# A change to a kernel

A Trainium2 kernel in Tile for eight cores. Each change is traced through the code before it is run; then its result is given, and at the end why.

## The inputs

From the reference program:

~~~python
D_MODEL = 1024
BATCH = 1
SEQ = 512
DEPTH = 2
GRID_W = 64
CTX_LEN = 256
HEAD_DIM = 64
N_Q_HEADS = 8
N_KV_HEADS = 2
Q_PER_KV = N_Q_HEADS // N_KV_HEADS
ATTN_WIDTH = N_Q_HEADS * HEAD_DIM
KV_WIDTH = N_KV_HEADS * HEAD_DIM
WINDOW = 128
BLOCK = 128
ROPE_BASE = 10000.0
POOL_WINDOWS = (2, 4, 8, 16)
POOL_GROUP = 64
POOL_WIDTH = POOL_GROUP * len(POOL_WINDOWS)
CONV_WIDTH = 256
CONV_K = 31
N_BRANCH = 3
SPLIT_POOL = POOL_WIDTH
SPLIT_Q = SPLIT_POOL + ATTN_WIDTH
SPLIT_K = SPLIT_Q + KV_WIDTH
SPLIT_V = SPLIT_K + KV_WIDTH
SPLIT_CONV = SPLIT_V + 2 * CONV_WIDTH
IN_WIDTH = SPLIT_CONV + N_BRANCH * D_MODEL
D_FF = 4 * D_MODEL
ALPHA = (2 * DEPTH) ** 0.25
BETA = (8 * DEPTH) ** -0.25
LN_EPS = 1e-5
NEG = -1e30
kernel_name = "hybrid_pool_swa_conformer_deepnorm_dit"
_drawn_inputs = setup_float32
def setup_float32(seed: int = 0) -> dict:
    key = jax.random.key(0)
    ks = jax.random.split(key, 32)
    f = jnp.float32
    D = D_MODEL
    def nrm(k, shape, s):
        return jax.random.normal(k, shape, f) * s
    return {
        "x": nrm(ks[0], (BATCH, SEQ, D), 1.0),
        "c": nrm(ks[1], (BATCH, D), 1.0),
        "ctx": nrm(ks[2], (BATCH, CTX_LEN, D), 1.0),
        "c_ctx": nrm(ks[3], (D,), 1.0),
        "w_mod": nrm(ks[4], (DEPTH, D, 6 * D), 0.5 * D ** -0.5),
        "b_mod": nrm(ks[5], (DEPTH, 6 * D), 0.02),
        "w_in": nrm(ks[6], (DEPTH, D, IN_WIDTH), D ** -0.5),
        "b_in": nrm(ks[7], (DEPTH, IN_WIDTH), 0.02),
        "pool_w": nrm(ks[8], (DEPTH, len(POOL_WINDOWS), POOL_GROUP, POOL_GROUP), POOL_GROUP ** -0.5),
        "pool_scale": 1.0 + nrm(ks[9], (DEPTH, POOL_WIDTH), 0.02),
        "w_pool_out": nrm(ks[10], (DEPTH, POOL_WIDTH, D), POOL_WIDTH ** -0.5),
        "attn_sink": nrm(ks[11], (DEPTH, N_Q_HEADS), 0.5),
        "w_attn_out": nrm(ks[12], (DEPTH, ATTN_WIDTH, D), ATTN_WIDTH ** -0.5),
        "conv_w": nrm(ks[13], (DEPTH, CONV_K, CONV_WIDTH), CONV_K ** -0.5),
        "conv_b": nrm(ks[14], (DEPTH, CONV_WIDTH), 0.02),
        "conv_ln_g": 1.0 + nrm(ks[15], (DEPTH, CONV_WIDTH), 0.02),
        "conv_ln_b": nrm(ks[16], (DEPTH, CONV_WIDTH), 0.02),
        "w_conv_out": nrm(ks[17], (DEPTH, CONV_WIDTH, D), CONV_WIDTH ** -0.5),
        "w_out": nrm(ks[18], (DEPTH, D, D), BETA * D ** -0.5),
        "ln1_g": 1.0 + nrm(ks[19], (DEPTH, D), 0.02),
        "ln1_b": nrm(ks[20], (DEPTH, D), 0.02),
        "w_mlp1": nrm(ks[21], (DEPTH, D, D_FF), D ** -0.5),
        "b_mlp1": nrm(ks[22], (DEPTH, D_FF), 0.02),
        "w_mlp2": nrm(ks[23], (DEPTH, D_FF, D), BETA * D_FF ** -0.5),
        "b_mlp2": nrm(ks[24], (DEPTH, D), 0.02),
        "ln2_g": 1.0 + nrm(ks[25], (DEPTH, D), 0.02),
        "ln2_b": nrm(ks[26], (DEPTH, D), 0.02),
    }
def setup_float32(seed=0):
    import zlib
    import numpy as np
    out = dict(_drawn_inputs(seed))
    spreads = {}
    factors = {'ctx': 8.0,
     'c_ctx': 4.197,
     'b_mod': 3.352,
     'b_in': 8.0,
     'pool_scale': 8.0,
     'attn_sink': 8.0,
     'w_attn_out': 2.76,
     'conv_b': 8.0,
     'conv_ln_g': 8.0,
     'conv_ln_b': 8.0,
     'b_mlp1': 8.0,
     'b_mlp2': 8.0}
    for name, (base, spread) in spreads.items():
        noise = np.random.default_rng([zlib.crc32(name.encode()), seed]).standard_normal(out[name].shape)
        drawn = base * np.exp(spread * noise) if base else spread * noise
        out[name] = __import__('jax').numpy.asarray(drawn.astype(out[name].dtype))
    for name, factor in factors.items():
        out[name] = (out[name] * factor).astype(out[name].dtype)
    return out
def setup_inputs():
    return {k: jnp.asarray(v).astype(jnp.bfloat16) for k, v in setup_float32(0).items()}
~~~

## The kernel

This version passes the check below. Parts that the changes do not touch are left out, as marked.

~~~python
import ml_dtypes
import numpy as np
from concourse import bass, mybir
BF = mybir.dt.bfloat16
F32 = mybir.dt.float32
AF = mybir.ActivationFunctionType
ALU = mybir.AluOpType
AX = mybir.AxisListType
RG = [list(range(8))]
ALPHA = 4.0 ** 0.25
EPS = 1e-5
NEG = -1e30
NG = 3
T = 256
f = 32
CTX = 2
NWARM = 6
def input_shard_spec():
    m = ("core_a", "core_b", "hbm")
    return {
        "w_mod": (None, m, None),
        "ctx": (None, m, None),
        "c": (None, m),
        "c_ctx": (m,),
        "w_mlp1": (None, None, m),
        "b_mlp1": (None, m),
        "w_mlp2": (None, m, None),
    }
def _tables():
    bf = ml_dtypes.bfloat16
    a = np.arange(128)
    ident = np.eye(128, dtype=np.float32)
    up = np.where(a[:, None] < a[None, :], NEG, 0.0).astype(np.float32)
    lo = np.where(a[:, None] > a[None, :], NEG, 0.0).astype(np.float32)
    swap = np.zeros((128, 128), np.float32)
    swap[a, a ^ 16] = 1.0
    mi = (a[:, None] % 64 == np.arange(64)[None, :]).astype(np.float32)
    gm = (a[:, None] // 32 == np.arange(4)[None, :]).astype(np.float32)
    cb = np.concatenate([ident, up, lo, swap, mi, gm], axis=1).astype(bf)
    t = np.arange(512)
    inv = 10000.0 ** (-np.arange(16, dtype=np.float64) / 16)
    d = np.arange(64)
    pos = np.where(d[:, None] < 32, (t // 64)[None, :], (t % 64)[None, :])
    ang = pos * inv[d % 16][:, None]
    sgn = np.where((d % 32) < 16, 1.0, -1.0)[:, None]
    cos = np.cos(ang)
    sin = np.sin(ang) * sgn
    rope = np.concatenate([np.concatenate([cos, cos], 0), np.concatenate([sin, sin], 0)], 1).astype(bf)
    icnt = np.zeros((8, 768), np.float32)
    taps = np.zeros((8, 2, 16), np.float32)
    for r in range(8):
        w = (2, 4, 8, 16)[r // 2]
        for off, L in ((0, 512), (512, 256)):
            tt = np.arange(L)
            lo_ = np.clip(tt - w // 2, 0, L)
            hi_ = np.clip(tt + w - w // 2, 0, L)
            icnt[r, off:off + L] = 1.0 / (hi_ - lo_)
        for s in range(15 - w // 2, 15 + w - w // 2):
            taps[r, s % 2, s // 2] = 1.0
    return cb, rope, icnt, taps.reshape(8, 32).astype(bf)
def v1(n):
    return .06 + n / 960
def v2(n):
    return .065 + n / 1920
def sc(n):
    return .095 + n / 1200
class Tok:
    __slots__ = ("t",)
    def __init__(self, t=0.0):
        self.t = t
class Ev:
    def __init__(self):
        self.tok = None
    def set(self, tok):
        self.tok = tok
TICK = 3.4133
T0 = 19.3
KINDS = ("qkv", "conv", "dwconv", "attn", "gates", "convnorm", "pool", "phase2", "mlp", "phase4")
PRIO = {}
# ... lines 80 to 93 left out
BIAS = 0.002
PRIO_X = {"modB": 21.9, "late": 29.1, "w0": 38.6, "w1": 30.6}
ORDER = [0, 1, 2]
LAT = {"PE": 0.2, "V": 0.14, "S": 0.16, "CD": 0.38, "D": 1.9, "P": 0.2}
class Sched:
    def __init__(self, banks):
        self.free_at = {"PE": 0.0, "V": 0.0, "S": 0.0, "D": 0.0, "P": 0.0}
        self.banks = [0.0] * banks
        self.threads = []
        self.n = 0
        self.cols = {}
        self.hot = {}
    def rate(self, i):
        if self.cols.get(i - 1, 0.0) < 3060:
            self.hot[i] = 0
            return 0.5
        self.hot[i] = self.hot.get(i - 1, 0) + 1
        return 1.0 if self.hot[i] == 1 else 0.8125
    def pe(self, t, work):
        while work > 1e-6:
            i = int(t / TICK + 1e-9)
            r = self.rate(i)
            w = min(work, ((i + 1) * TICK - t) * r)
            self.cols[i] = self.cols.get(i, 0.0) + w * 2200
            work -= w
            t = t + w / r + 1e-7
        return t
    def add(self, gen, prio):
        self.n += 1
        th = [prio, self.n, gen, None]
        self.threads.append(th)
        self.step(th, None)
    def step(self, th, val):
        try:
            th[3] = th[2].send(val)
        except StopIteration:
            th[3] = None
            self.threads.remove(th)
    def est(self, th):
        r = th[3]
        if isinstance(r, Ev):
            return None if r.tok is None else -1.0
        if r[0] == "ps":
            keep = 2 if th[2].__name__ in ("gates", "mlp") else 0
            if len(self.banks) <= keep:
# ... lines 139 to 149 left out
    def free(self, tok):
        self.banks.append(tok.t)
    def run(self):
        while self.threads:
# ... lines 154 to 172 left out
            r = th[3]
            if r[0] == "ps":
                self.banks.remove(min(self.banks))
                self.step(th, Tok(t))
            else:
                e, dur = r[0], r[1]
# ... lines 179 to 184 left out
                self.free_at["D" if e == "CD" else e] = end
                self.step(th, Tok(end + LAT[e]))
def kernel(tc, ins, outs):
    nc = tc.nc
# ... lines 189 to 192 left out
    icnt_d = nc.inline_tensor(icnt_np, name="tab_icnt")
    taps_d = nc.inline_tensor(taps_np, name="tab_taps")
    pid = nc.sync.partition_id()
    gpid = nc.gpsimd.partition_id()
    nc.scalar.preload_act_table_set("natural_log_exp_and_others")
    E = mybir.EngineType
    with tc.sbuf_pool(name="wp", bufs=1) as wp, tc.sbuf_pool(name="ap", bufs=1) as ap, \
            tc.sbuf_pool(name="tp", bufs=1) as tp, tc.psum_pool(name="pp", bufs=8) as pp:
        with tc.manual_schedule(engines={E.PE, E.DVE, E.Activation, E.SP}):
            _emit(tc, nc, ins, out, wp, ap, tp, pp, pid, gpid, cb_d, rope_d, icnt_d, taps_d)
def _emit(tc, nc, ins, out, wp, ap, tp, pp, pid, gpid, cb_d, rope_d, icnt_d, taps_d):
    V, S, PE, dma, gdma = nc.vector, nc.scalar, nc.tensor, nc.sync.dma_start, nc.gpsimd.dma_start
    sch = Sched(8)
    last_pe = [None]
    def mm(*a, **k):
        last_pe[0] = PE.matmul(*a, **k)
    def psum(dt=F32):
        n = 512 if dt == F32 else 1024
        t_ = pp.tile([128, n], dt, name="ps_f" if dt == F32 else "ps_b", tag="ps")
        return t_
    x = ins["x"][0]
    xt = ap.tile([96, 1024], BF, name="xt", tag="ff0")
    dma(out=xt[0:64, :], in_=x.rearrange("(g s) d -> g s d", g=2)[:, bass.ds(pid * 32, 32), :])
    sdma = S.dma_start
    c2 = wp.tile([2, 128], BF, name="c2")
    sdma(out=c2[0:1, :], in_=ins["c"][:, :])
    sdma(out=c2[1:2, :], in_=ins["c_ctx"][:].unsqueeze(0))
    sdma(out=xt[64:96, :], in_=ins["ctx"][0])
    cb = wp.tile([128, 580], BF, name="cb")
    sdma(out=cb[:, 0:128], in_=cb_d[:, 0:128])
# ... lines 223 to 225 left out
    def mod_pieces(l):
        t_ = wp.tile([128, 6144], BF, name=f"wmod{l}", tag="wmod")
        wmod[l] = t_
        src = ins["w_mod"][l]
        return [(lambda h=h: dma(out=t_[:, h * 1024:(h + 1) * 1024], in_=src[:, h * 1024:(h + 1) * 1024]), .79) for h in range(6)]
    def win_pieces(l):
        wi = wp.tile([128, 8, 672], BF, name=f"win{l}", tag="wmod" if l else "win0")
        win[l] = wi
        src = ins["w_in"][l].rearrange("(k p) c -> p k c", p=128)
        ps = [(0, 64, pid * 64 + 256, .73), (64, 64, (pid // 4) * 64 + 768, .73), (128, 64, (pid // 4) * 64 + 896, .73),
              (192, 32, pid * 32 + 1024, .45), (224, 32, pid * 32, .45), (256, 32, pid * 32 + 1280, .45)]
        r = [(lambda o=o, n=n, c=c: dma(out=wi[:, :, o:o + n], in_=src[:, :, bass.ds(c, n)]), d) for o, n, c, d in ps]
        for h in range(2):
            r.append((lambda h=h: dma(out=wi[:, h * 4:h * 4 + 4, 288:672], in_=src[:, h * 4:h * 4 + 4, bass.ds(pid * 384 + 1536, 384)]), 1.16))
        return r
    def wb_pieces(l):
        t_ = wp.tile([128, 8, 1024], BF, name=f"wb{l}", tag="wb")
        wb[l] = t_
        a = ins["w_attn_out"][l].rearrange("(r i p) n -> i r p n", i=4, p=16)
        c = ins["w_conv_out"][l].rearrange("(r i p) n -> i r p n", i=2, p=16)
        po = ins["w_pool_out"][l].rearrange("(k p) n -> p k n", p=128)
        r = [(lambda i=i: dma(out=t_[:, i, :], in_=a[i]), .79) for i in range(4)]
        r += [(lambda i=i: dma(out=t_[:, 4 + i, :], in_=c[i]), .79) for i in range(2)]
        r += [(lambda i=i: dma(out=t_[:, 6 + i, :], in_=po[:, i, :]), .79) for i in range(2)]
        return r
    def big_pieces(store, l, nm, src, K, n, step):
        t_ = wp.tile([128, K, n], BF, name=f"{nm}{l}", tag=nm)
        store[l] = t_
        s_ = src.rearrange("(k p) n -> p k n", p=128)
        return [(lambda h=h: dma(out=t_[:, h:h + step, :], in_=s_[:, h:h + step, :]), step * n * 256 / 334e3) for h in range(0, K, step)]
    win, wb, wo, w1, w2 = {}, {}, {}, {}, {}
    rA = wp.tile([32, 128], BF, name="rA")
    rB = wp.tile([105, 128], BF, name="rB")
    rM = wp.tile([96, 128], BF, name="rM")
    nc.gpsimd.memset(rA[:], 0.0)
    nc.gpsimd.memset(rB[96:105, :], 0.0)
    b = ins["b_in"]
    gdma(out=rM[:], in_=ins["b_mod"].rearrange("l (k p) -> (l k) p", p=128))
    gp4 = gpid // 4
    gdma(out=rA[18:20, 0:64], in_=b[:, bass.ds(gpid * 64 + 256, 64)])
    gdma(out=rA[18:20, 64:128], in_=b[:, bass.ds(gp4 * 64 + 768, 64)])
    gdma(out=rA[20:22, 0:32], in_=b[:, bass.ds(gpid * 32 + 1024, 32)])
    gdma(out=rA[20:22, 32:64], in_=b[:, bass.ds(gpid * 32, 32)])
    gdma(out=rA[24:26, 0:64], in_=b[:, bass.ds(gp4 * 64 + 896, 64)])
    skb = wp.tile([128, 2], BF, name="skb")
    taps = wp.tile([128, 2, 16], BF, name="taps")
    bd = wp.tile([128, 2, 2, 256], BF, name="bd")
    pw1 = wp.tile([128, 2, 2, 64], BF, name="pw1")
    def small_params(after):
        def gdma(**k):
            i_ = nc.gpsimd.dma_start(**k)
            tc.add_manual_dep(i_.ins, after.ins.name, mybir.DependencyInfo(mybir.DependencyClass.Sync, mybir.DependencyReason.DATA),
                              reason="after the first exchanges")
        gdma(out=rB[100:103, :], in_=b[1, bass.ds(gpid * 384 + 1536, 384)].rearrange("(k p) -> k p", p=128))
        gdma(out=rB[103:105, 64:96], in_=ins["conv_b"][:, bass.ds(gpid * 32, 32)])
        nc.gpsimd.memset(taps[:], 0.0)
        for s in range(2):
            for l in range(2):
                gdma(out=taps[s * 64:s * 64 + 32, l, 0:16 - s],
                     in_=ins["conv_w"][l][s:31:2, :].rearrange("t c -> c t")[bass.ds(gpid * 32, 32), :])
                if l == 0:
                    for l2 in range(2):
                        gdma(out=taps[s * 64 + 32:s * 64 + 64, l2, :],
                             in_=taps_d[bass.ds(gpid, 1), s * 16:(s + 1) * 16].to_broadcast([32, 16]))
        for l in range(2):
            gdma(out=skb[:, l:l + 1], in_=ins["attn_sink"][l][bass.ds(gpid, 1)].unsqueeze(0).to_broadcast([128, 1]))
        for q, nm in ((92, "conv_ln_g"), (96, "conv_ln_b")):
            for l in range(2):
                gdma(out=rB[q + 2 * l:q + 2 * l + 2, :].rearrange("i (r p) -> i r p", p=16),
                     in_=ins[nm][l].rearrange("(r i p) -> i r p", i=2, p=16))
        for l in range(2):
            for i in range(2):
                gdma(out=pw1[:, l, i, :], in_=ins["pool_w"][l].rearrange("g (h i q) d -> i (g h) q d", h=2, i=2)[i])
        for l in range(2):
            for i in range(2):
                nc.gpsimd.tensor_tensor(bd[:, l, i, :].rearrange("p (g d) -> p g d", g=4),
                                        pw1[:, l, i, :].unsqueeze(1).to_broadcast([128, 4, 64]),
                                        cb[:, 576:580].unsqueeze(2).to_broadcast([128, 4, 64]), op=ALU.mult)
    rope = wp.tile([128, 1024], BF, name="rope")
    icnt = wp.tile([128, 768], F32, name="icnt")
    mp0, wp0 = mod_pieces(0), win_pieces(0)
    for fn, _ in mp0[0:2] + wp0[0:6]:
        fn()
    cb_rest()
    for i, nm in enumerate(("ln1_g", "ln1_b", "ln2_g", "ln2_b", "b_mlp2")):
        dma(out=rB[i * 16:i * 16 + 16, :], in_=ins[nm].rearrange("l (k p) -> (l k) p", p=128))
    dma(out=rB[80:88, :], in_=ins["b_mlp1"].rearrange("l (k p) -> (l k) p", p=128))
    dma(out=rB[88:92, :], in_=ins["pool_scale"].rearrange("l (k p) -> (l k) p", p=128))
    loaded = {}
    def loader():
        misc = [(lambda: dma(out=rope[:], in_=rope_d[:]), .8),
                (lambda: dma(out=icnt[96:128, :], in_=icnt_d[bass.ds(pid, 1), :].to_broadcast([32, 768])), .3)]
        plan = [("m0", lambda: misc + wp0[6:] + mp0[2:], None), ("wb0", lambda: wb_pieces(0), None), ("wo0", lambda: big_pieces(wo, 0, "wo", ins["w_out"][0], 8, 1024, 2), None),
                ("w10", lambda: big_pieces(w1, 0, "w1", ins["w_mlp1"][0], 8, 512, 4), None),
                ("w20", lambda: big_pieces(w2, 0, "w2", ins["w_mlp2"][0], 4, 1024, 2), None),
                ("wm1", lambda: mod_pieces(1), "mod0c"),
                ("win1", lambda: win_pieces(1), "mod1"),
                ("wb1", lambda: wb_pieces(1), "p2done"),
                ("wo1", lambda: big_pieces(wo, 1, "wo", ins["w_out"][1], 8, 1024, 2), None),
                ("w11", lambda: big_pieces(w1, 1, "w1", ins["w_mlp1"][1], 8, 512, 4), "mlpdone"),
                ("w21", lambda: big_pieces(w2, 1, "w2", ins["w_mlp2"][1], 4, 1024, 2), None)]
        for nm, mk, gate in plan:
            if gate:
                yield evs[gate]
            for fn, d in mk():
                tok = yield ("D", d, [])
                i_ = fn()
                if last_pe[0] is not None:
                    tc.add_manual_dep(i_.ins, last_pe[0].ins.name,
                                      mybir.DependencyInfo(mybir.DependencyClass.Sync, mybir.DependencyReason.DATA),
                                      reason="pace the load")
            loaded[nm].set(tok)
    for nm in ("m0", "wb0", "wo0", "w10", "w20", "wm1", "win1", "wb1", "wo1", "w11", "w21"):
        loaded[nm] = Ev()
    evs = {k: Ev() for k in ("sk", "dg", "mod0", "mod0c", "mod1", "p2done", "mlpdone")}
    ones = wp.tile([128, 1], BF, name="ones")
    V.memset(ones[:], 1.0)
    onesD = wp.tile([128, 128], BF, name="onesD")
    V.memset(onesD[:], 1.0 / 1024)
    onesC = wp.tile([128, 128], BF, name="onesC")
    V.memset(onesC[:], 1.0 / 256)
    eps = wp.tile([128, 1], F32, name="eps")
    V.memset(eps[:], EPS)
    def bc(p8, k=8):
        return p8.unsqueeze(2).to_broadcast([128, k, f])
    def bm(pf, k=8):
        return pf.unsqueeze(1).to_broadcast([128, k, f])
    def k8(ps_):
        return ps_[:, 0:8 * f].rearrange("p (c t) -> p c t", t=f)
    cf = wp.tile([2, 128], F32, name="cf")
# ... lines 356 to 359 left out
    sc2 = wp.tile([2, 128], BF, name="sc2")
# ... lines 361 to 363 left out
    scT = wp.tile([128, 2], BF, name="scT")
    S.activation(scT[:], pst[:, 0:2], AF.Copy)
    pm0 = psum()
    def compute_mod(l, pm, c0, c1):
        for c in range(c0, c1):
            mm(pm[:, (c - c0) * 2:(c - c0) * 2 + 2], wmod[l][:, c * 128:(c + 1) * 128], scT[:], start=True, stop=True)
    def share_mod(l, pm, c0, c1):
        n = (c1 - c0) * 2
        mine = wp.tile([128, n], F32, name=f"mmine{l}{c0}")
        V.tensor_copy(mine[:], pm[:, 0:n])
        allm = ap.tile([128, 8, n], F32, name=f"mall{l}{c0}", tag=f"oam{l}{c0}")
        with tc.collective(replica_groups=RG, shared_outs=[allm[:]], sems=1, stream="mod") as cc:
            (rv,) = cc.sems
            inc = cc.remote_dma_broadcast_einops(allm[:], mine[:], remote_sem=rv, repeat="R p e -> S p R e")
            cc.wait_inc(rv, inc, acquire=[allm[:]])
        return allm
    def spread_mod(l, allm, c0, c1):
        v0, v1 = c0 // 8, c1 // 8
        m = mods[l]
        for t in range(2):
            V.tensor_reduce(m[:, t, v0:v1, :].rearrange("p v k -> p (v k)"),
                            allm[:].rearrange("p r (e t) -> p t e r", t=2)[:, t], axis=AX.X, op=ALU.add)
        V.tensor_tensor(m[:, :, v0:v1, :].rearrange("p t v k -> p t (v k)"), m[:, :, v0:v1, :].rearrange("p t v k -> p t (v k)"),
                        prM[:, l, c0:c1].unsqueeze(1).to_broadcast([128, 2, c1 - c0]), op=ALU.add)
    mods = {l: wp.tile([128, 2, 6, 8], F32, name=f"mod{l}") for l in range(2)}
    st = wp.tile([96, 2, 6], F32, name="st")
# ... lines 390 to 392 left out
    mv = wp.tile([96, 2], F32, name="mv")
    V.bn_aggr(mv[:], st[:])
    rs = wp.tile([96, 1], F32, name="rs")
    S.activation(rs[:], mv[:, 1:2], AF.Ln, bias=eps[0:96, :])
    S.activation(rs[:], rs[:], AF.Exp, scale=-0.5)
    allm0 = share_mod(0, pm0, 0, 16)
    gdma(out=rA[20:22, 64:96], in_=b[:, bass.ds(gpid * 32 + 1280, 32)])
    gdma(out=rA[12:15, :], in_=b[0, bass.ds(gpid * 384 + 1536, 384)].rearrange("(k p) -> k p", p=128))
    xn = ap.tile([96, 1024], BF, name="xn", tag="ff1")
    V.tensor_scalar(xn[:], xt[:], mv[:, 0:1], rs[:], op0=ALU.subtract, op1=ALU.mult)
# ... lines 403 to 413 left out
    for g in order:
        n_ = tp.tile([128, 8, f], BF, name="n0", tag=f"h{g}")
        src = pn[:, 0:768].rearrange("p (k t) -> p k t", t=96)[:, :, g * 32:(g + 1) * 32]
        if g == 0:
            S.activation(n_[:], src, AF.Copy)
        else:
            V.tensor_copy(n_[:], src)
        Hn[g] = ap.tile([128, 8, 8, f], BF, name=f"Hn{g}", tag=f"P{g}")
        with tc.collective(replica_groups=RG, shared_outs=[Hn[g][:]], sems=1, stream=f"g{g}") as cc:
            (rv,) = cc.sems
            inc = cc.remote_dma_broadcast_einops(
                Hn[g][:].rearrange("p r k f -> p r (k f)"), n_[:].rearrange("p k f -> p (k f)"),
                remote_sem=rv, repeat="R p e -> S p R e")
            cc.wait_inc(rv, inc, acquire=[Hn[g][:]])
    pwm = psum()
    ptm = psum(BF)
    PE.transpose(ptm[:, 0:96], rM[:], ident[0:96, 0:96])
    prM = wp.tile([128, 2, 48], F32, name="prM")
    V.tensor_copy(prM[:].rearrange("p l c -> p (l c)"), ptm[:, 0:96])
    for v in (1, 4):
        V.tensor_scalar(prM[:, :, v * 8:v * 8 + 8], prM[:, :, v * 8:v * 8 + 8], 1.0, None, op0=ALU.add)
    for k in range(8):
        PE.transpose(px[:, k * 96:(k + 1) * 96], xt[:, k * 128:(k + 1) * 128], ident[0:96, 0:96])
    for i in range(NWARM):
        PE.matmul(pwm[:], ident[0:96, :], xn[:, 0:512], start=True, stop=True)
    spread_mod(0, allm0, 0, 16)
    for g in order:
        X[g] = ap.tile([128, 8, f], BF, name=f"X{g}", tag=f"X{g}")
        V.tensor_copy(X[g][:], px[:, 0:768].rearrange("p (k t) -> p k t", t=96)[:, :, g * 32:(g + 1) * 32])
    pt = psum(BF)
    PE.transpose(pt[:, 0:32], rA[:], ident[0:32, 0:32])
    prA = wp.tile([128, 32], F32, name="prA")
    for t0 in sch.free_at:
        sch.free_at[t0] = T0
    gb = {}
    prm = {}
    prB = wp.tile([128, 105], F32, name="prB")
    sk = wp.tile([128, 2], F32, name="sk")
    dg = wp.tile([128, 2, 16, 64], BF, name="dg")
    def late_params():
        yield Ev0
        yield ("V", 0.2, [Tok(T0 + 9.5)])
        V.tensor_copy(sk[:], skb[:])
        evs["sk"].set(Tok(T0 + 9.5))
        for l in range(2):
            for hh in range(2):
                t = yield ("V", 0.6, [Tok(T0 + 9.5)])
                V.tensor_tensor(dg[:, l, hh * 8:hh * 8 + 8, :], mi.unsqueeze(1).to_broadcast([128, 8, 64]),
                                taps[:, l, hh * 8:hh * 8 + 8].unsqueeze(2).to_broadcast([128, 8, 64]), op=ALU.mult)
            if l == 0:
                evs["dg"].set(t)
                p = yield ("ps", "PE", [Tok(T0 + 12)])
                pB = psum(BF)
                yield ("PE", 0.1, [Tok(T0 + 12)])
                PE.transpose(pB[:, 0:105], rB[:], ident[0:105, 0:105])
                t = yield ("V", 0.2, [Tok(T0 + 12)])
                V.tensor_copy(prB[:], pB[:, 0:105])
                sch.free(t)
                evs["late"].set(t)
    Ev0 = Ev()
    evs["late"] = Ev()
    def gbias(l):
        t_ = wp.tile([128, 2, 8], F32, name=f"gb{l}")
        V.tensor_tensor(t_[:], mods[l][:, :, 5, :], prB[:, 64 + 8 * l:72 + 8 * l].unsqueeze(1).to_broadcast([128, 2, 8]), op=ALU.mult)
        gb[l] = t_
    def modB():
        yield loaded["m0"]
        for l, c0, c1, w_, e in ((0, 16, 48, "m0", "mod0"), (1, 0, 48, "wm1", "mod1")):
            tw = yield loaded[w_]
            p = yield ("ps", "PE", [tw])
            pm = psum()
            t = yield ("PE", .03 * (c1 - c0), [tw])
            compute_mod(l, pm, c0, c1)
            if l == 0:
                evs["mod0c"].set(t)
            t = yield ("V", 0.15, [t])
            allm = share_mod(l, pm, c0, c1)
            sch.free(t)
            t = yield ("CD", 1.1, [t])
            yield evs["late"]
            t = yield ("V", 1.2, [t])
            spread_mod(l, allm, c0, c1)
            gbias(l)
            evs[e].set(t)
    def layer_norm(u, k, on, tu, g):
        p = yield ("ps", "PE", [tu])
        pm = psum()
        t = yield ("PE", .027 * k, [tu], 1)
        for i in range(k):
            mm(pm[:, 0:f], on[:], u[:, i, :], start=(i == 0), stop=(i == k - 1))
        t = yield ("V", v1(k * f), [t])
        d = tp.tile([128, 8, f], BF, name="ln_d", tag=f"ln_d{g}")
        V.tensor_tensor(d[:, 0:k, :], u[:, 0:k, :], bm(pm[:, 0:f], k), op=ALU.subtract)
        sch.free(t)
        q = tp.tile([128, 8, f], BF, name="ln_q", tag=f"ln_q{g}")
        t = yield ("S", sc(k * f), [t])
        S.activation(q[:, 0:k, :], d[:, 0:k, :], AF.Square)
        p = yield ("ps", "PE", [t])
        pv = psum()
        t = yield ("PE", .027 * k, [t], 1)
# ... lines 514 to 516 left out
        r = tp.tile([128, f], F32, name="ln_r", tag=f"ln_r{g}")
# ... lines 518 to 520 left out
        rb = tp.tile([128, f], BF, name="ln_rb", tag=f"ln_rb{g}")
        S.activation(rb[:], r[:], AF.Exp, scale=-0.5)
        t = yield ("V", v2(k * f), [t])
        n = tp.tile([128, 8, f], BF, name="ln_n", tag=f"ln_q{g}")
# ... lines 525 to 527 left out
    def spread(l, which, tag, src, after):
        t = yield ("S", .31, after)
        w_ = wp.tile([128, 8, f], BF, name=f"w_{tag}{l}", tag=f"w_{tag}")
        S.activation(w_[:], bc(src), AF.Copy)
        wide[which] = (w_, t)
    def widen(l):
        tl = yield evs["late"]
        tm = yield evs["mod0"]
        if l:
            tm = yield evs["mod1"]
            yield evs["p4done"]
        m = mods[l]
        lcs = (0, 1) if l == 0 else (0,)
        for nm, c0 in (("l1g", 8 * l), ("l1b", 16 + 8 * l)):
            yield from spread(l, (l, nm), nm, prB[:, c0:c0 + 8], [tl])
        for lc in lcs:
            for nm, v in (("sc2", 4), ("sh2", 3)):
                yield from spread(l, (l, nm, lc), f"{nm}{lc}", m[:, lc, v, :], [tm])
        evs[f"wideA{l}"].set(wide[l, "sh2", lcs[-1]][1])
        for nm, c0 in (("l2g", 32 + 8 * l), ("l2b", 48 + 8 * l)):
            yield from spread(l, (l, nm), nm, prB[:, c0:c0 + 8], [tl])
        evs[f"wideB{l}"].set(wide[l, "l2b"][1])
        if l == 0:
            tm = yield evs["mod1"]
            for lc in lcs:
                for nm, v in (("sc1", 1), ("sh1", 0)):
                    yield from spread(l, (l, nm, lc), f"{nm}{lc}", mods[1][:, lc, v, :], [tm])
            evs["wideC"].set(wide[l, "sh1", 1][1])
    for k_ in ("wideA0", "wideB0", "wideA1", "wideB1", "wideC", "p4done"):
        evs[k_] = Ev()
    def affine(dst, n, a, b_, tn, g):
        t = yield ("V", v2(256), [tn])
        t_ = tp.tile([128, 8, f], BF, name="aff", tag=f"aff{g}")
        V.tensor_tensor(t_[:], n, wide[a][0][:], op=ALU.mult)
        t = yield ("V", v2(256), [t])
        V.tensor_tensor(dst, t_[:], wide[b_][0][:], op=ALU.add)
        return t
    def exchange(buf, src, stream, dur, tsrc, **pat):
        t = yield ("CD", dur, [Tok(tsrc.t + .38)])
        with tc.collective(replica_groups=RG, shared_outs=[buf[:]], sems=1, stream=stream) as cc:
            (rv,) = cc.sems
            d_ = pat.pop("dst", None)
            inc = cc.remote_dma_broadcast_einops(buf[:] if d_ is None else d_, src, remote_sem=rv, **pat)
            cc.wait_inc(rv, inc, acquire=[buf[:]])
        return t
    def gather_h(l, g, h, th):
        dst = ap.tile([128, 8, 8, f], BF, name=f"H{g}", tag=f"H{g}")
        t = yield from exchange(dst, h[:].rearrange("p k f -> p (k f)"), f"g{g}", 1.46, th,
                                dst=dst[:].rearrange("p r k f -> p r (k f)"), repeat="R p e -> S p R e")
        return dst, t
    def start_h(g):
        T1 = T0 + 1.46 * order.index(g)
        lc = 1 if g == CTX else 0
        m = mods[0]
        H[0, g] = ap.tile([128, 8, 8, f], BF, name=f"H{g}", tag=f"H{g}")
        tv = ts = Tok(T1)
        for k in range(8):
            if k == 4:
                HE[0, g].set(Tok(max(tv.t, ts.t)))
            if k % 3 != 2:
                tv = yield ("V", .256, [Tok(T1)])
                v_ = V.tensor_scalar(H[0, g][:, :, k, :], Hn[g][:, :, k, :], m[:, lc, 1, k:k + 1], m[:, lc, 0, k:k + 1], op0=ALU.mult, op1=ALU.add)
                if k == 0 and g == order[0]:
                    small_params(v_)
            else:
                ts = yield ("S", .49, [Tok(T1)])
                S.activation(H[0, g][:, :, k, :], Hn[g][:, :, k, :], AF.Identity, bias=m[:, lc, 0, k:k + 1], scale=m[:, lc, 1, k:k + 1])
        if g == order[0]:
            yield ("V", .1, [])
            V.tensor_copy(prA[:], pt[:, 0:32])
        HE2[0, g].set(Tok(max(tv.t, ts.t)))
        if g == order[-1]:
            Ev0.set(Tok(T0 + 6))
    sch.add(loader(), 1000)
    sch.add(late_params(), PRIO_X["late"])
# ... lines 603 to 608 left out
    def layer(l):
# ... lines 610 to 614 left out
        Q, K, VV, F_, G_, FT, GT, FA, FTA = {}, {}, {}, {}, {}, {}, {}, {}, {}
# ... lines 616 to 619 left out
        XL = ap.tile([128, 544], BF, name="XL", tag=f"XL{l}")
        XC = ap.tile([128, 288], BF, name="XC", tag="XC") if not last else None
        for t_, n in ((XL, 512), (XC, 256)):
            if t_ is not None:
                nc.gpsimd.memset(t_[:, 0:16], 0.0)
                nc.gpsimd.memset(t_[:, n + 14:n + 32], 0.0)
        for g in full:
            F_[g] = ap.tile([128, T], BF, name=f"F{g}", tag=f"F{g}")
            FA[g] = ap.tile([64, T], BF, name=f"FA{g}", tag=f"FA{g}")
        wdep = [loaded["win1"]] if last else []
        def qkv(g):
# ... lines 631 to 634 left out
            rhs = lambda k: H[l, g][:, :, k, :]
            p = yield ("ps", "PE", [tH])
            p1 = psum()
            for h in range(2):
                t = yield ("PE", .44, [(HE, HE2)[h][l, g]])
                for k in range(h * 4, h * 4 + 4):
                    mm(p1[:, 0:T], wi[:, k, 0:128], rhs(k), start=(k == 0), stop=(k == 7))
            p = yield ("ps", "PE", [tH])
            pv = psum()
            for h in range(2):
# ... lines 645 to 648 left out
            K[g] = ap.tile([64, T], BF, name=f"K{g}", tag=f"K{g}")
            Q[g] = ap.tile([64, T], BF, name=f"Q{g}", tag=f"Q{g}")
# ... lines 651 to 657 left out
            else:
                t1 = yield ("V", .395, [t])
                r1 = tp.tile([128, T], BF, name="rt1", tag=f"rt1{g}")
                V.scalar_tensor_tensor(r1[:], p1[:, 0:T], pqk, rope[:, g * T:g * T + T], op0=ALU.add, op1=ALU.mult)
                t2 = yield ("V", .395, [t])
                r2 = tp.tile([128, T], BF, name="rt2", tag=f"rt2{g}")
                V.scalar_tensor_tensor(r2[:], p1[:, 0:T], pqk, rope[:, 512 + g * T:512 + g * T + T], op0=ALU.add, op1=ALU.mult)
                sch.free(t2)
                p = yield ("ps", "PE", [t2])
                pq = psum()
                t = yield ("PE", .45, [t2])
# ... lines 669 to 674 left out
                V.tensor_scalar(Q[g][:], pq[0:64, 0:T], 0.125, None, op0=ALU.mult)
                t = Tok(max(t.t, t1.t))
                sch.free(t)
            tqk = t
            t = yield ("S", .3, [tv_])
            vT = tp.tile([128, T], BF, name="vT", tag=f"vT{g}")
            S.activation(vT[:], pv[:, 0:T], AF.Identity, bias=pvb)
            sch.free(t)
            p = yield ("ps", "PE", [t])
            pvt = psum()
            t = yield ("PE", .06, [t])
            for b_ in range(2):
                mm(pvt[:, b_ * 64:b_ * 64 + 64], vT[:, b_ * 128:b_ * 128 + 128], mi, start=True, stop=True)
            VV[g] = ap.tile([128, 2, 64], BF, name=f"V{g}", tag=f"V{g}")
            t = yield ("V", .2, [t])
            V.tensor_copy(VV[g][:].rearrange("p b d -> p (b d)"), pvt[:, 0:128])
            sch.free(t)
            ev["qkv", g].set(Tok(max(t.t, tqk.t)))
        def conv(g):
            tH = yield HE[l, g]
            for w_ in wdep:
                yield w_
            wi = win[l]
            p = yield ("ps", "PE", [tH])
            p2 = psum()
            for h in range(2):
# ... lines 701 to 705 left out
            sg = tp.tile([128, T], F32, name="sg", tag=f"sg{g}")
# ... lines 707 to 721 left out
            V.tensor_copy(xp[64:96, 14 + o:14 + o + T], xp[0:32, 15 + o:15 + o + T])
            ev["xp", g].set(t)
        def dwconv(g):
            parts = [(CTX, 0, 0, 512), (CTX, 128, 128, 640)] if g == CTX else [(0, 0, 0, 0), (1, T, 0, T)]
            W = 128 if g == CTX else T
            ts = []
            for g2 in ([CTX] if g == CTX else [0, 1]):
                ts.append((yield ev["xp", g2]))
            ts.append((yield evs["dg"]))
            tl_ = yield evs["late"]
            p = yield ("ps", "PE", ts)
            xp = XC if g == CTX else XL
            pc = psum()
# ... lines 735 to 741 left out
            for i, (g2, o, fo, io) in enumerate(parts):
                tw = yield ("V", v1(W), [tpe])
                pw = tp.tile([128, T], F32, name="pw", tag=f"sg{g2}")
                V.tensor_tensor(pw[96:128, 0:W], pc[i * 64 + 32:i * 64 + 64, 0:W], icnt[96:128, io:io + W], op=ALU.mult)
                tc_ = yield ("S", sc(W) + .05, [tpe, tl_])
                S.activation(F_[g2][64:96, fo:fo + W], pc[i * 64:i * 64 + 32, 0:W], AF.Identity, bias=pcb[64:96, :])
                tfr.append(Tok(max(tc_.t, tw.t)))
                t = yield ("V", v1(W), [tw])
                V.tensor_tensor(F_[g2][96:128, fo:fo + W], pw[96:128, 0:W], xp[96:128, 14 + o:14 + o + W], op=ALU.subtract)
                fin[g2] = Tok(max(t.t, tc_.t, fin[g2].t if g2 in fin else 0))
            for g2 in fin:
                ev["fc", g2].set(fin[g2])
            sch.free(Tok(max(x_.t for x_ in tfr)))
        def attn(g):
            ts = []
            for g2 in ([CTX] if g == CTX else [CTX, 0, 1]):
                ts.append((yield ev["qkv", g2]))
            ts.append((yield evs["sk"]))
            mx = tp.tile([128, 2, 3], F32, name="mx", tag=f"mx{g}")
            V.tensor_copy(mx[:], sk[:, l:l + 1].unsqueeze(2).to_broadcast([128, 2, 3]))
            ac = tp.tile([128, 2, 3], F32, name="ac", tag=f"ac{g}")
            V.memset(ac[:], 0.0)
            locs = [[] if g == CTX else [kb for kb in (n - 1, n, n + 1) if 0 <= kb < 4] for n in (2 * g, 2 * g + 1)]
            p = yield ("ps", "PE", ts)
            pc = psum()
            t = yield ("PE", .22, ts)
# ... lines 768 to 773 left out
            for b_ in range(2):
                loc, n = locs[b_], 2 * g + b_
                if not loc:
                    continue
                p = yield ("ps", "PE", ts)
                pl = pls_[b_] = psum()
                t = yield ("PE", .055 * (2 * len(loc) - 1), ts)
# ... lines 781 to 789 left out
            nm = tp.tile([128, 2], F32, name="nm", tag=f"nm{g}")
            Pr = tp.tile([128, 2, 640], BF, name="Pr", tag=f"Pr{g}")
            PT = tp.tile([128, 2, 640], BF, name="PT", tag=f"PT{g}")
            dn = tp.tile([128, 2], F32, name="dn", tag=f"dn{g}")
            dgn = tp.tile([128, 2, 128], BF, name="dgn", tag=f"dgn{g}")
            td = [None, None]
            for b_ in range(2):
# ... lines 797 to 808 left out
                t = yield ("S", .15, [tn])
                S.activation(ac[:, b_, 2:3], nm[:, b_:b_ + 1], AF.Exp, bias=sk[:, l:l + 1])
                td[b_] = t
            p = yield ("ps", "PE", td)
            po = psum()
            t = None
            for b_ in range(2):
# ... lines 816 to 823 left out
                for i0, i1 in ((0, 4), (4, nb)):
                    i1 = min(i1, nb)
                    if i1 <= i0:
                        continue
                    p = yield ("ps", "PE", [tg])
                    pt_ = psum()
                    t = yield ("PE", .055 * (i1 - i0), [tg])
# ... lines 831 to 839 left out
                    te.append(t)
                t = Tok(max(x_.t for x_ in te))
                td[b_] = t
            nbs = [2 + len(locs[b_]) for b_ in range(2)]
# ... lines 844 to 855 left out
            S.activation(FA[g][:, 128:256], po[64:128, 0:128], AF.Copy)
            t = Tok(max(t.t, t1.t))
            sch.free(t)
            ev["fa", g].set(t)
        def gates(g):
            tH = yield HE[l, g]
# ... lines 862 to 864 left out
            G_[g] = ap.tile([128, 3, T], BF, name=f"G{g}", tag=f"G{g}")
            for c in range(3):
                p = yield ("ps", "PE", [tH])
                pg = psum()
                for h in range(2):
# ... lines 870 to 873 left out
                e = tp.tile([128, T], F32, name="ge", tag=f"ge{c % 2}{g}")
# ... lines 875 to 882 left out
            GT[g] = ap.tile([128, 8, 3, f], BF, name=f"GT{g}", tag=f"GT{g}")
            t = yield from exchange(GT[g], G_[g][:], f"x{g}", .55, t, rearrange="R p c (S f) -> S p R c f")
            ev["gt", g].set(t)
        def feats(g):
            tb = yield ev["fc", g]
            FT[g] = ap.tile([128, 4, f], BF, name=f"FT{g}", tag=f"FT{g}")
            t = yield from exchange(FT[g], F_[g][64:128, :].rearrange("p (s f) -> p s f", f=f), f"c{g}", .1, tb,
                                    rearrange="R (i p) S f -> S (R p) i f", sizes={"p": 16})
            ev["ft", g].set(t)
        def featsa(g):
            ta = yield ev["fa", g]
            FTA[g] = ap.tile([128, 4, f], BF, name=f"FTA{g}", tag=f"FTA{g}")
            t = yield from exchange(FTA[g], FA[g][:].rearrange("p (s f) -> p s f", f=f), f"g{g}", .1, ta,
                                    rearrange="R (i p) S f -> S (R p) i f", sizes={"p": 16})
            ev["fta", g].set(t)
        cvs, pls = {}, {}
        def convnorm(g):
            tf = yield ev["ft", g]
            n, t = yield from layer_norm(FT[g][:, 0:2, :], 2, onesC, tf, g)
            z = tp.tile([128, 2, f], F32, name="z", tag=f"z{g}")
# ... lines 903 to 906 left out
            zc = tp.tile([128, 2, f], F32, name="zc", tag=f"zc{g}")
# ... lines 908 to 915 left out
            cv = tp.tile([128, 2, f], BF, name="cv", tag=f"cv{g}")
            V.tensor_tensor(cv[:], z[:], zc[:], op=ALU.mult)
            cvs[g] = cv
            ev["cv", g].set(t)
        def pool(g):
            tf = yield ev["ft", g]
            p = yield ("ps", "PE", [tf])
            pp_ = psum()
            t = yield ("PE", .15, [tf])
# ... lines 925 to 928 left out
            pl = tp.tile([128, 2, f], BF, name="pl", tag=f"pl{g}")
            V.tensor_tensor(pl[:], pp_[:, 0:2 * f].rearrange("p (e t) -> p e t", e=2),
                            prB[:, 88 + 2 * l:90 + 2 * l].unsqueeze(2).to_broadcast([128, 2, f]), op=ALU.mult)
            sch.free(t)
            pls[g] = pl
            ev["pl", g].set(t)
        H2 = {}
        def phase2(g):
            lc = 1 if g == CTX else 0
            m = mods[l]
            tg = yield ev["gt", g]
            yield evs[f"mod{l}"]
            yield evs[f"wideA{l}"]
            tw = yield loaded[f"wb{l}"]
            wbt = wb[l]
            gt = GT[g][:].rearrange("p r c f -> p (r c) f")
            xa = tp.tile([128, 8, f], BF, name="xa", tag=f"xa{g}")
# ... lines 946 to 948 left out
            for br, wk in ((0, (6, 7)), (2, (4, 5)), (1, (0, 1, 2, 3))):
# ... lines 950 to 955 left out
                if br == 1:
                    ts = yield ev["fta", g]
                    src = FTA[g]
                p = yield ("ps", "PE", [ts, tw])
                py = psum()
                t = yield ("PE", .0265 * 8 * len(wk), [ts, tw], 1)
# ... lines 962 to 966 left out
                y = tp.tile([128, 8, f], BF, name=f"y{br}", tag=f"y{br}{g}")
# ... lines 968 to 970 left out
                if len(ys) == 2:
                    t01 = yield ("V", .2, [t])
                    m01 = tp.tile([128, 8, f], BF, name="m01", tag=f"m01{g}")
                    V.tensor_tensor(m01[:], ys[0][:], ys[1][:], op=ALU.add)
            t = yield ("V", .2, [t])
            mm_ = tp.tile([128, 8, f], BF, name="mm", tag=f"mm{g}")
            V.tensor_tensor(mm_[:], m01[:], ys[2][:], op=ALU.add)
            two = yield loaded[f"wo{l}"]
            p = yield ("ps", "PE", [t, two])
            pw = psum()
            tin = t
# ... lines 982 to 986 left out
            u = tp.tile([128, 8, f], BF, name="u", tag=f"u{g}")
            ut = tp.tile([128, 8, f], BF, name="ut", tag=f"ge0{g}")
# ... lines 989 to 993 left out
            X[g] = ap.tile([128, 8, f], BF, name=f"X{g}", tag=f"X{g}")
            t = yield from affine(X[g][:], n1[:], (l, "l1g"), (l, "l1b"), t, g)
            n2, t = yield from layer_norm(X[g], 8, onesD, t, g)
            h = tp.tile([128, 8, f], BF, name="h", tag=f"h{g}")
            t = yield from affine(h[:], n2[:], (l, "sc2", lc), (l, "sh2", lc), t, g)
            H2[g], t = yield from gather_h(l, g, h, t)
            ev["h2", g].set(t)
            done["p2"] += 1
            if done["p2"] == 3:
                evs["p2done"].set(t)
        R8 = {}
        def mlp(g):
# ... lines 1006 to 1008 left out
            ff = ap.tile([128, 4, T], BF, name=f"ff{g}", tag=f"ff{g}")
            tfs = []
            pend = None
            def evac(c, p_, t):
                t = yield ("S", .36, [t])
                rl = tp.tile([128, T], BF, name="rl", tag=f"rl{c % 2}{g}")
                S.activation(rl[:], p_[:, 0:T], AF.Relu, bias=prB[:, 80 + 4 * l + c:81 + 4 * l + c])
                sch.free(t)
                t = yield ("V", .2, [t])
                V.tensor_tensor(ff[:, c, :], rl[:], rl[:], op=ALU.mult)
                tfs.append(t)
            for c in range(4):
                p = yield ("ps", "PE", [tH, tw1])
                p_ = psum()
                for h in range(2):
# ... lines 1024 to 1031 left out
            Pt = ap.tile([128, 8, 8, f], BF, name=f"P{g}", tag=f"P{g}")
# ... lines 1033 to 1048 left out
            for j in range(4):
                p = yield ("ps", "PE", tfs + [tw2])
                p_ = psum()
                for mm2 in range(2):
# ... lines 1053 to 1060 left out
            R8[g] = ap.tile([128, 8, 8, f], BF, name=f"R8{g}", tag=f"H{g}")
            t = yield from exchange(R8[g], Pt[:].rearrange("p s m t -> p s (m t)"), f"g{g}", 1.46, Tok(max(x_.t for x_ in tl)),
                                    dst=R8[g][:].rearrange("p r m t -> p r (m t)"), rearrange="R p S e -> S p R e")
            ev["r8", g].set(t)
            done["mlp"] += 1
            if done["mlp"] == 3:
                evs["mlpdone"].set(t)
        def phase4(g):
            lc = 1 if g == CTX else 0
# ... lines 1070 to 1072 left out
            xa = tp.tile([128, 8, f], BF, name="xa4", tag=f"xa4{g}")
            V.scalar_tensor_tensor(xa[:], X[g][:], ALPHA, bc(gb[l][:, lc, :]), op0=ALU.mult, op1=ALU.add)
            yield evs[f"wideB{l}"]
            tr = yield ev["r8", g]
            p = yield ("ps", "PE", [tr])
            p_ = psum()
            t = yield ("PE", .9, [tr])
# ... lines 1080 to 1082 left out
            u = tp.tile([128, 8, f], BF, name="u", tag=f"u{g}")
# ... lines 1084 to 1086 left out
            X[g] = ap.tile([128, 8, f], BF, name=f"X{g}", tag=f"X{g}")
            t = yield from affine(X[g][:], n1[:], (l, "l2g"), (l, "l2b"), t, g)
            if not last:
                tm = yield evs["wideC"]
                n2, t = yield from layer_norm(X[g], 8, onesD, t, g)
                h = tp.tile([128, 8, f], BF, name="h", tag=f"h{g}")
                t = yield from affine(h[:], n2[:], (l, "sc1", lc), (l, "sh1", lc), t, g)
                H[1, g], t = yield from gather_h(l, g, h, t)
                HE[1, g].set(t)
                done["p4"] += 1
                if done["p4"] == 3:
                    evs["p4done"].set(t)
            else:
                p = yield ("ps", "PE", [t])
                pt = psum(BF)
                t = yield ("PE", .5, [t])
# ... lines 1103 to 1106 left out
                o_ = tp.tile([128, 256], BF, name="o_", tag=f"m01{g}")
                V.tensor_copy(o_[:], pt[:, 0:256])
                sch.free(t)
                oa = ap.tile([128, 8, 256], BF, name=f"oa{g}", tag=f"P{g}")
# ... lines 1111 to 1115 left out
        def go(fn, i, g):
            k = fn.__name__
            sch.add(fn(g), PRIO[l, k, g])
# ... lines 1119 to 1129 left out
    def second():
        yield evs["mod1"]
        layer(1)
    sch.add(second(), 0)
    sch.run()
~~~

## The check

Each version is built for the chip and then run in the instruction-level simulator with its race detector on. The run must end, and the outputs must be finite and agree with the reference within bounds. A version can fail by a data race, a semaphore race, a deadlock, NaN or inf, wrong values, a read of memory that it has not written, or a refusal by the build. The simulator fills memory that was never written with NaN and refuses most reads of bytes that still belong to an earlier tile. Tile gives a tile its slot at its first write; tiles of one tag take their slots in the order in which the code first writes them, while other ready work may be reordered; a deadlock over slots is found when the kernel is built.

## Change 1, to the kernel above

~~~diff
--- before.py
+++ after.py
@@ -14,7 +14,7 @@
 T = 256
 f = 32
 CTX = 2
-NWARM = 6
+NWARM = 7
 def input_shard_spec():
     m = ("core_a", "core_b", "hbm")
     return {
@@ -276,23 +276,23 @@
             i_ = nc.gpsimd.dma_start(**k)
             tc.add_manual_dep(i_.ins, after.ins.name, mybir.DependencyInfo(mybir.DependencyClass.Sync, mybir.DependencyReason.DATA),
                               reason="after the first exchanges")
-        gdma(out=rB[100:103, :], in_=b[1, bass.ds(gpid * 384 + 1536, 384)].rearrange("(k p) -> k p", p=128))
-        gdma(out=rB[103:105, 64:96], in_=ins["conv_b"][:, bass.ds(gpid * 32, 32)])
         nc.gpsimd.memset(taps[:], 0.0)
-        for s in range(2):
-            for l in range(2):
+        gdma(out=skb[:], in_=ins["attn_sink"][:, bass.ds(gpid, 1)].rearrange("l o -> o l").to_broadcast([128, 2]))
+        def conv_taps(l):
+            for s in range(2):
                 gdma(out=taps[s * 64:s * 64 + 32, l, 0:16 - s],
                      in_=ins["conv_w"][l][s:31:2, :].rearrange("t c -> c t")[bass.ds(gpid * 32, 32), :])
-                if l == 0:
-                    for l2 in range(2):
-                        gdma(out=taps[s * 64 + 32:s * 64 + 64, l2, :],
-                             in_=taps_d[bass.ds(gpid, 1), s * 16:(s + 1) * 16].to_broadcast([32, 16]))
-        for l in range(2):
-            gdma(out=skb[:, l:l + 1], in_=ins["attn_sink"][l][bass.ds(gpid, 1)].unsqueeze(0).to_broadcast([128, 1]))
+        conv_taps(0)
+        for s in range(2):
+            gdma(out=taps[s * 64 + 32:s * 64 + 64, :, :],
+                 in_=taps_d[bass.ds(gpid, 1), s * 16:(s + 1) * 16].unsqueeze(1).to_broadcast([32, 2, 16]))
+        gdma(out=rB[103:105, 64:96], in_=ins["conv_b"][:, bass.ds(gpid * 32, 32)])
         for q, nm in ((92, "conv_ln_g"), (96, "conv_ln_b")):
             for l in range(2):
                 gdma(out=rB[q + 2 * l:q + 2 * l + 2, :].rearrange("i (r p) -> i r p", p=16),
                      in_=ins[nm][l].rearrange("(r i p) -> i r p", i=2, p=16))
+        gdma(out=rB[100:103, :], in_=b[1, bass.ds(gpid * 384 + 1536, 384)].rearrange("(k p) -> k p", p=128))
+        conv_taps(1)
         for l in range(2):
             for i in range(2):
                 gdma(out=pw1[:, l, i, :], in_=ins["pool_w"][l].rearrange("g (h i q) d -> i (g h) q d", h=2, i=2)[i])
@@ -452,21 +452,21 @@
     dg = wp.tile([128, 2, 16, 64], BF, name="dg")
     def late_params():
         yield Ev0
-        yield ("V", 0.2, [Tok(T0 + 9.5)])
+        yield ("V", 0.2, [Tok(T0 + 6.5)])
         V.tensor_copy(sk[:], skb[:])
-        evs["sk"].set(Tok(T0 + 9.5))
+        evs["sk"].set(Tok(T0 + 6.5))
         for l in range(2):
             for hh in range(2):
-                t = yield ("V", 0.6, [Tok(T0 + 9.5)])
+                t = yield ("V", 0.6, [Tok(T0 + (19 if l else 9.8))])
                 V.tensor_tensor(dg[:, l, hh * 8:hh * 8 + 8, :], mi.unsqueeze(1).to_broadcast([128, 8, 64]),
                                 taps[:, l, hh * 8:hh * 8 + 8].unsqueeze(2).to_broadcast([128, 8, 64]), op=ALU.mult)
             if l == 0:
                 evs["dg"].set(t)
-                p = yield ("ps", "PE", [Tok(T0 + 12)])
+                p = yield ("ps", "PE", [Tok(T0 + 13.5)])
                 pB = psum(BF)
-                yield ("PE", 0.1, [Tok(T0 + 12)])
+                yield ("PE", 0.1, [Tok(T0 + 13.5)])
                 PE.transpose(pB[:, 0:105], rB[:], ident[0:105, 0:105])
-                t = yield ("V", 0.2, [Tok(T0 + 12)])
+                t = yield ("V", 0.2, [Tok(T0 + 13.5)])
                 V.tensor_copy(prB[:], pB[:, 0:105])
                 sch.free(t)
                 evs["late"].set(t)
~~~

### Trace

1. The diff in order.
 - `NWARM` 6 to 7: one more matmul into `pwm` (PSUM tag "ps"), reading `ident` and `xn`.
 - `small_params`: the `rB[100:103]` and `rB[103:105, 64:96]` loads move later, so the `taps` memset leads. One DMA fills both `skb` columns. Taps are split into `conv_taps(0)` and `conv_taps(1)`. One DMA per `s` fills both layers of the pool taps.
 - `late_params`: scheduler tokens change to 6.5 for `sk`, 9.8 and 19 for `dg`, and 13.5 for the `rB` transpose. No buffer, tag or shape changes.

2. Warm matmul. The loop is `PE.matmul(pwm[:], ident[0:96, :], xn[:, 0:512], start=True, stop=True)`. Trip 0, trip 3 and trip 6 all write the same [128, 512] fp32 area, which is 2 KiB, one bank. Contraction is 96 on both operands. The neighbours are the `px` transposes before it and the `pt` transpose after, each in its own PSUM tile. Could accumulation or a second writer matter? Each trip has `start=True`, no printed line reads `pwm`, and the Trainium skill states that matmuls start and complete in program order. `xn` was written by `V.tensor_scalar` before. Nothing depends on the count.

3. `skb`. The source is `ins["attn_sink"]`, [2, 8]. The slice `[:, bass.ds(gpid, 1)]` gives [2, 1], the rearrange gives [1, 2] with a step of 8 elements, and the broadcast gives [128, 2] with partition step 0. Destination `skb[:]` is [128, 2] bf16.
 For core 5, column 0 receives element 5 and column 1 receives element 13, which are `attn_sink[0, 5]` and `attn_sink[1, 5]`. The old pair of DMAs produced the same.
 Is a strided last dimension legal? The Trainium skill says it lowers to one descriptor per element, and names no prohibition. 256 short runs are far from a limit of 65,535, and that limit concerns the other queues anyway. The source repeats, which is allowed, while each destination element is named once. The dtype is bf16 on both sides. The operand is sound.

4. Pool taps. `taps_d[bass.ds(gpid, 1), s*16:(s+1)*16]` is [1, 16]. `unsqueeze(1)` makes [1, 1, 16], and the broadcast makes [32, 2, 16]. The destination is `taps[s * 64 + 32:s * 64 + 64, :, :]`, [32, 2, 16].
 Trip s=0 covers partitions 32..63 with columns 0..15 of the table. Trip s=1 covers 96..127 with columns 16..31. Both layers get the same 16 values, as the old `l2` loop gave. The source table is bf16 through `.astype(bf)`, so no cast arises.

5. Convolution taps. `conv_taps(0)` writes partitions 0..31 with 16 columns (`s:31:2` from 0 has 16 entries), then 64..95 with 15 columns (from 1 there are 15). `conv_taps(1)` does the same at layer index 1. Column 15 of partitions 64..95 remains unloaded: is it NaN? `nc.gpsimd.memset(taps[:], 0.0)` covers all 128 partitions and both layers before either call in program order, and the tracked write-after-write dependency makes the loads wait. All four quarters of both layers hold data: 0..31 and 64..95 from `conv_w`, the other two from step 4. `l` in `conv_taps` is a parameter, so there is no late-binding error. The local `gdma` is the wrapper with the manual dependency, defined above the nested function, and it is called with keywords only.

6. `rB`. Row coverage: 0..79 from five 16-row loads, 80..87, 88..91, 92..95 and 96..99 from the norm loads, 100..102 gate biases, 103..104 `conv_b` in columns 64..95. The unfilled columns of rows 103 and 104 come from `nc.gpsimd.memset(rB[96:105, :], 0.0)`, earlier in the code. Moving the row 100..102 load after the norm loads overlaps no row: 96+2+2 ends at 100. `PE.transpose(pB[:, 0:105], rB[:], ...)` is emitted after all of these, because `late_params` starts at `Ev0`, set at the end of the last `start_h`.

7. Can `Ev0` be met before `small_params` runs? The call sits at `k == 0` of the first group with token T0, while `Ev0` is set by the last group after eight trips with tokens at T0 + 2.92. Their relative start is untouched. Every read of `skb`, `taps` and `rB` therefore comes later in program order, and the data waits come from tracked accesses. The guessed times 6.5, 9.8 and 13.5 choose queue position only. If a DMA lands later than guessed, Vector or TensorE stalls at that point.

8. Could such a stall become a cycle? The Vector copy of `skb` waits for a DMA that waits for `v_`, the first Vector `tensor_scalar` of `start_h`, already earlier on that queue. The `taps` DMAs wait for `v_` and for the memset. None of these waits for `sk`, `dg` or `prB`. The `bd` products, also behind them on Pool, wait for `pw1` and `cb` only. Among these no edge returns.

9. Layer 1 of `dg`. `evs["dg"].set(t)` still fires only after layer 0, while the layer 1 products now carry T0 + 19 = 38.3. Could layer 1's `dwconv` be emitted before `dg[:, 1]` is written? It needs `ev["xp", g2]`, whose convolution needs `HE[1, g]`. That is set in layer 0's `phase4` after `r8`, `mlp`, `h2` and `phase2`, and `phase2` itself waits for `wideA0`, which waits for `late`. Layer 1 also waits for `mod1`, whose second trip takes weights gated on `mod0c`. After `late` is set at about T0 + 13.7, `late_params` needs only two Vector turns. The exchanges modelled between include 1.46 twice, plus several layer norms and the MLP. Part of `run` is left out, so the exact choice rule is unseen; the margin is still large. The event itself would not protect this read, so the closure rests on that chain.

10. `sk` earlier. `attn` reads `sk` after `yield evs["sk"]`, and that event is set after `V.tensor_copy(sk[:], skb[:])` is emitted. Both columns of `skb` exist by one DMA. Attention may now precede `late`. The printed attention lines read `sk`, Q, K and V, not `prB`; its other lines are left out. The users of `prB` that show a wait use `late` directly (`dwconv`, `widen`, `modB`) or follow from it (`convnorm` and `pool` through `ft`, `mlp` through `h2`).

11. PSUM slots. `pB` is taken at a "ps" request and freed by `sch.free(t)` after the copy to `prB`, as one bank among eight. A shifted token changes who is next, while each request still removes a bank and each free follows the last reader in program order. Streams `g{g}` keep their order per group, since `featsa`, `gather_h` and the MLP exchange form a data chain. The count cannot exceed eight through this change.

12. Weighing. Shapes, values and coverage are preserved by the merged DMAs, and the moved loads remain before their readers. The riskiest access is layer 1's read of `dg[:, 1]`, closed by the `HE[1, g]` chain through `phase4`. A smaller risk is a builder objection to the two new broadcast patterns, for which no rule is met. The forecast is a pass.

Verdict before the run: it passes the check (chance of passing: 90 in 100).

### Result

The version passed the check.

## Why change 1 passed

A near version read memory that it had not written, or went out of bounds:

~~~text
concourse.bass_interp.WorkerFailure: Worker process crashed during simulation: 1 (exit code 1), 2 (exit code 1), 4 (exit code 1), 5 (exit code 1), 6 (exit code 1), 8 (exit code 1)
Worker 1 raised RuntimeError: Attempt to read data for sbuf tensor taps_133 (id: 13) accessed memory that's partially uninitialized
(The other workers' errors are in this exception's `raised`, and on stderr.)
~~~

From that version to this one:

~~~diff
--- before.py
+++ after.py
@@ -277,4 +277,5 @@
             tc.add_manual_dep(i_.ins, after.ins.name, mybir.DependencyInfo(mybir.DependencyClass.Sync, mybir.DependencyReason.DATA),
                               reason="after the first exchanges")
+        nc.gpsimd.memset(taps[:], 0.0)
         gdma(out=skb[:], in_=ins["attn_sink"][:, bass.ds(gpid, 1)].rearrange("l o -> o l").to_broadcast([128, 2]))
         def conv_taps(l):
~~~

The easiest place to break was column 15 of partitions 64..95 of `taps`, in both layers. `out=taps[s * 64:s * 64 + 32, l, 0:16 - s]` fills 16 columns at `s` = 0 but 15 at `s` = 1, because `s:31:2` yields 15 entries from 1. The merged table loads, one per `s`, cover 32..63 and 96..127 only, so no DMA writes that column. `nc.gpsimd.memset(taps[:], 0.0)`, ahead of both `conv_taps` calls, writes it.

The first printed reader is the Vector product into `dg`, over all 128 partitions. At `hh` = 1 it takes columns 8..15, so it includes the gap. The later loads overlap the memset's bytes, and Tile tracks write-after-write, so the zeros land first.

The near version differs by that one line. Its run stopped with "Attempt to read data for sbuf tensor taps_133" and "partially uninitialized", which fits a tile written everywhere but this column. The message names the tensor, not the reading instruction; the `dg` product at `hh` = 1 is the likely one. The deciding rule, that a Vector instruction such as this product may not read never-written SBUF memory, comes from the check and the message. Every other byte of `taps` is loaded as the passing kernel loaded it.

On a chip. No chip run of this version is shown, and a pass in the simulator leaves that open.

The trace in hindsight. The forecast was right. Step 5 decided it: it counted 16 and 15 entries, named column 15 of 64..95 and closed it with the memset, the line the near version lacks.

Step 9 undercounts in "include 1.46 twice": between `late` and `HE[1, g]` stand three such exchanges, `gather_h` in `phase2`, the one into `R8`, and `gather_h` in `phase4`. Its conclusion, and step 12's "closed by the `HE[1, g]` chain", rest on a margin: nothing in that chain waits for the layer 1 products, and `run` is partly left out. Step 10 is false in "The printed attention lines read `sk`, Q, K and V": they read `sk` and tiles such as `nm` and `po`, while the reads of Q, K and V, like the wait of `mlp` for `h2`, are in left-out lines. So its claim that attention does not need `prB` rests on lines not shown. The pass settles these doubts for this schedule, including the builder's acceptance of both new broadcasts.

To carry over. When DMAs that fill a tile in parts are regrouped, count the columns each trip writes against what the reader takes, and keep the memset that covers the shorter trip ahead of them.
